# A change to a kernel

A Trainium2 kernel in Tile. Each change is traced through the code before it is run; then its result is given, and at the end why.

## The inputs

From the reference program:

~~~python
D_MODEL = 1024
BATCH = 1
SEQ = 512
DEPTH = 2
ATT_HEAD_DIM = 64
ATT_WIDTH = D_MODEL // 2
ATT_HEADS = ATT_WIDTH // ATT_HEAD_DIM
Q_BLOCK = 128
LRU_WIDTH = D_MODEL
LRU_BLOCK_DIM = 64
LRU_BLOCKS = LRU_WIDTH // LRU_BLOCK_DIM
LRU_CONV = 4
LRU_C = 8.0
RWKV_HEAD_DIM = 64
RWKV_WIDTH = D_MODEL // 2
RWKV_HEADS = RWKV_WIDTH // RWKV_HEAD_DIM
DECAY_LORA = 64
AAA_LORA = 64
GATE_LORA = 128
RWKV_GN_EPS = 64e-5
D_FF = ((8 * D_MODEL // 3 + 127) // 128) * 128
N_BRANCH = 3
N_SUB = 3
N_ADA = 3 * N_SUB
LN_EPS = 1e-5
DEEPNORM_ALPHA = (2 * DEPTH) ** 0.25
DEEPNORM_BETA = (8 * DEPTH) ** -0.25
ATT_COLS = 3 * ATT_WIDTH + ATT_HEADS
LRU_COLS = 2 * LRU_WIDTH
RWKV_COLS = 3 * RWKV_WIDTH + DECAY_LORA + AAA_LORA + GATE_LORA
GATE_COLS = N_BRANCH * D_MODEL
D_IN = ATT_COLS + LRU_COLS + RWKV_COLS + GATE_COLS
kernel_name = "hybrid_fox_rglru_rwkv7_macaron_deepnorm"
~~~

The reference program's inputs, by name, type and shape:

~~~text
x: float32 [1, 512, 1024]
c: float32 [1, 1024]
ada_w: float32 [2, 1024, 9216]
ada_b: float32 [2, 9216]
ln_g: float32 [2, 3, 1024]
ln_b: float32 [2, 3, 1024]
ffn_up: float32 [2, 2, 1024, 5632]
ffn_down: float32 [2, 2, 2816, 1024]
w_in: float32 [2, 1024, 8456]
fox_f_bias: float32 [2, 8]
lru_conv_w: float32 [2, 4, 1024]
lru_conv_b: float32 [2, 1024]
lru_ga_w: float32 [2, 16, 64, 64]
lru_ga_b: float32 [2, 1024]
lru_gx_w: float32 [2, 16, 64, 64]
lru_gx_b: float32 [2, 1024]
lru_lambda: float32 [2, 1024]
rwkv_mu: float32 [2, 1792]
rwkv_w0: float32 [2, 512]
rwkv_w2: float32 [2, 64, 512]
rwkv_a0: float32 [2, 512]
rwkv_a2: float32 [2, 64, 512]
rwkv_g2: float32 [2, 128, 512]
rwkv_k_k: float32 [2, 512]
rwkv_k_a: float32 [2, 512]
rwkv_r_k: float32 [2, 8, 64]
rwkv_gn_w: float32 [2, 512]
rwkv_gn_b: float32 [2, 512]
w_proj_a: float32 [2, 512, 1024]
w_proj_b: float32 [2, 1024, 1024]
w_proj_c: float32 [2, 512, 1024]
w_out: float32 [2, 1024, 1024]
~~~

## The kernel

This version passes the check below. Parts that the changes do not touch are left out, as marked.

~~~python
import math
from contextlib import ExitStack
import concourse.bass as bass
import concourse.tile as tile
from concourse import mybir
from concourse._compat import with_exitstack
from concourse.masks import make_identity
F32 = mybir.dt.float32
F32R = mybir.dt.float32r
AF = mybir.ActivationFunctionType
ALU = mybir.AluOpType
PSUM = bass.MemoryType.PSUM
P = 128
S = 512
D = 1024
DFF = 2816
NT = S // P
KB = D // P
ALPHA = 4 ** 0.25
LN_EPS = 1e-5
U8 = mybir.dt.uint8
I32 = mybir.dt.int32
H = 8
DH = 64
NC = S // 64
WBASE = {"raw": 3, "hi": 4}
WEXT = {"raw": 0, "hi": 5}
BANKS = {"g": 2, "s": 3, "r": 2, "c": 1}
WIDE = {"g": "ggrr", "s": "sssc"}
CHUNKS = (4, 4, 4, 5, 5)
EXPC = math.exp(-0.5)
GN_EPS = 64e-5
LRU_C = 8.0
O_ATT, O_LRU, O_RWKV, O_GATE = 0, 1544, 3592, 5384
VECS = [("lru_conv_w", 32), ("lru_conv_b", 8), ("lru_ga_b", 8), ("lru_gx_b", 8), ("lru_lambda", 8),
        ("rwkv_mu", 14), ("rwkv_w0", 4), ("rwkv_a0", 4), ("rwkv_k_k", 4), ("rwkv_k_a", 4), ("rwkv_r_k", 4),
        ("rwkv_gn_w", 4), ("rwkv_gn_b", 4)]
class Trunk:
    def __init__(self, ctx, tc, a, out):
        self.tc, self.nc, self.a, self.out = tc, tc.nc, a, out
        self.bg = []
        self.n = 0
        self.on_pool = False
        self.wmode, self.wcount = "all", {"raw": -1, "hi": -1}
        self.cp = ctx.enter_context(tc.tile_pool(name="const", bufs=1))
        self.wp = ctx.enter_context(tc.tile_pool(name="weights", bufs=1))
        self.sp = ctx.enter_context(tc.tile_pool(name="small", bufs=3))
        self.pp = ctx.enter_context(tc.tile_pool(name="psum", bufs=1, space=PSUM))
        self.wide, self.turn = True, {"g": -1, "s": -1}
        self.dp = ctx.enter_context(tc.tile_pool(name="spill", bufs=1, space=bass.MemoryType.DRAM))
        self.xs = self.dp.tile([S, D], F32, name="xspill")
        nc, cp = self.nc, self.cp
        self.hhi = cp.tile([P, KB, S], F32R, name="hhi")
        self.hlo = cp.tile([P, KB, S], F32R, name="hlo")
        self.ident = cp.tile([P, P], F32, name="ident")
        make_identity(nc, self.ident)
        self.ones = cp.tile([P, P], F32, name="ones")
        nc.vector.memset(self.ones, 1.0)
        self.mhalf = cp.tile([P, 8], F32, name="mhalf")
        nc.vector.memset(self.mhalf, -0.5)
        self.masks()
    def masks(self):
        nc, cp = self.nc, self.cp
        with self.tc.tile_pool(name="mk", bufs=1) as mp:
            s = mp.tile([P, 64], I32, name="mk_s")
            t = mp.tile([P, 64], I32, name="mk_t")
            x = mp.tile([P, 64], I32, name="mk_x")
            e = mp.tile([P, 64], I32, name="mk_e")
            f = mp.tile([P, 64], I32, name="mk_f")
            nc.gpsimd.iota(s, pattern=[[0, 64]], base=0, channel_multiplier=1)
            nc.gpsimd.iota(t, pattern=[[1, 64]], base=0, channel_multiplier=0)
            nc.vector.tensor_scalar(out=s, in0=s, scalar1=63, scalar2=None, op0=ALU.bitwise_and)
            nc.vector.tensor_tensor(out=x, in0=s, in1=t, op=ALU.bitwise_xor)
            self.mq = cp.tile([P, 6, 64], U8, name="mq")
            self.mt = cp.tile([P, 6, 64], U8, name="mt")
            for l in range(6):
                nc.vector.tensor_scalar(out=e, in0=x, scalar1=l, scalar2=None, op0=ALU.arith_shift_right)
                nc.vector.tensor_scalar(out=e, in0=e, scalar1=1, scalar2=None, op0=ALU.is_equal)
                for pos, m in ((t, self.mq), (s, self.mt)):
                    nc.vector.tensor_scalar(out=f, in0=pos, scalar1=l, scalar2=1, op0=ALU.arith_shift_right,
                                            op1=ALU.bitwise_and)
                    nc.vector.tensor_tensor(out=f, in0=f, in1=e, op=ALU.bitwise_and)
                    nc.vector.tensor_copy(m[:, l, :], f)
            nc.vector.tensor_tensor(out=e, in0=t, in1=s, op=ALU.is_gt)
            nc.vector.tensor_tensor(out=f, in0=t, in1=s, op=ALU.is_ge)
            self.amask = cp.tile([P, 2, P], F32, name="amask")
            for par in range(2):
                r0, a0 = (0, 64) if par == 0 else (64, 0)
                nc.vector.tensor_copy(self.amask[:, par, r0 : r0 + 64], f)
                nc.vector.tensor_copy(self.amask[:, par, a0 : a0 + 64], e)
        self.id64 = cp.tile([P, 64], F32, name="id64")
        nc.vector.tensor_copy(self.id64[0:64], self.ident[0:64, 0:64])
        nc.vector.tensor_copy(self.id64[64:P], self.ident[64:P, 64:P])
        self.hones = cp.tile([P, P], F32, name="hones")
        nc.vector.memset(self.hones, 0.0)
        nc.vector.memset(self.hones[0:64, 0:64], 1.0)
        nc.vector.memset(self.hones[64:P, 64:P], 1.0)
        self.causal = cp.tile([P, P], F32, name="causal")
        nc.vector.memset(self.causal, 0.0)
        nc.gpsimd.affine_select(out=self.causal, in_=self.causal, pattern=[[-1, P]], compare_op=ALU.is_ge,
                                fill=-1e30, base=0, channel_multiplier=1)
    def nm(self, s):
        self.n += 1
        return f"{s}_{self.n}"
    def ps(self, tag):
        if self.wide:
            self.turn[tag] = i = (self.turn[tag] + 1) % 4
            tag = WIDE[tag][i]
        return self.pp.tile([P, 512], F32, tag=tag, bufs=BANKS[tag], name=self.nm("p" + tag))
    def open_res(self):
        self.res = ExitStack()
        self.lp = self.res.enter_context(self.tc.tile_pool(name=self.nm("res"), bufs=1, reuse_waits="tile"))
        self.xt = self.lp.tile([P, NT, D], F32, name=self.nm("xt"))
        self.gb = self.lp.tile([P, D], F32, name=self.nm("gb"))
        self.lng = self.lp.tile([P, D], F32, name=self.nm("lng"))
        self.lnb = self.lp.tile([P, D], F32, name=self.nm("lnb"))
    def slot(self, kind):
        nb, ne = WBASE[kind], WEXT[kind]
        if self.wmode == "base" or not ne:
            return self.wp, nb
        if self.wmode == "ext":
            return self.we, ne
        i = self.wcount[kind] = (self.wcount[kind] + 1) % (nb + ne)
        return (self.wp, nb) if i < nb else (self.we, ne)
    def open_we(self):
        self.wes = ExitStack()
        self.we = self.wes.enter_context(self.tc.tile_pool(name=self.nm("we"), bufs=1, reuse_waits="tile"))
    def raw(self, *aps):
        pool, n = self.slot("raw")
        t = pool.tile([P, 2048], F32, tag="raw", bufs=n, name=self.nm("raw"))
        views, o = [], 0
        for ap in aps:
            k, c = ap.shape[1], ap.shape[2]
            v = t[:, o : o + k * c].rearrange("p (k c) -> p k c", k=k)
            self.nc.sync.dma_start(out=v, in_=ap)
            views.append(v)
            o += k * c
        return views
    def split_w(self, v, pool=None, bufs=None):
        k, c = v.shape[1], v.shape[2]
        if pool is None:
            pool, bufs = self.slot("hi")
        hi = pool.tile([P, k, c], F32R, tag="hi", bufs=bufs, name=self.nm("hi"))
        lo = pool.tile([P, k, c], F32R, tag="lo", bufs=bufs, name=self.nm("lo"))
        self.nc.scalar.activation(hi, v, AF.Copy)
        eng = self.nc.gpsimd if self.on_pool else self.nc.vector
        eng.tensor_tensor(out=lo, in0=v, in1=hi.bitcast(F32), op=ALU.subtract)
        return hi, lo
    def mm3(self, ps, lhi, llo, rhi, rlo, start, stop):
        mm = self.nc.tensor.matmul
        mm(out=ps, lhsT=lhi, rhs=rhi, start=start, stop=False)
        mm(out=ps, lhsT=lhi, rhs=rlo, start=False, stop=False)
        mm(out=ps, lhsT=llo, rhs=rhi, start=False, stop=stop)
    def bg_step(self, n=1):
        for _ in range(n):
            while self.bg:
                try:
                    next(self.bg[0])
                    break
                except StopIteration:
                    self.bg.pop(0)
            if not self.bg:
                return
    def bg_drain(self):
        while self.bg:
            self.bg_step()
    def load_c(self):
        nc = self.nc
        c8 = self.lp.tile([P, D], F32, tag="tmp", bufs=1, name="c8")[0:KB, 0:P]
        nc.sync.dma_start(out=c8, in_=self.a["c"].rearrange("o (k p) -> (o k) p", p=P))
        ps = self.ps("s")
        nc.tensor.transpose(ps[:, 0:KB], c8, self.ident[0:KB, 0:KB])
        self.cact = self.cp.tile([P, KB], F32, name="cact")
        nc.scalar.activation(self.cact, ps[:, 0:KB], AF.Silu)
    def ada(self, l, v, dst, const, op):
        nc = self.nc
        w = self.a["ada_w"][l, :, v * D : (v + 1) * D].rearrange("(k p) f -> p k f", p=P)
        acc = self.wp.tile([P, D], F32, tag="acc", bufs=1, name=self.nm("acc"))
        nc.gpsimd.memset(acc, 0.0)
        nc.sync.dma_start(out=acc[0:1, :], in_=self.a["ada_b"][l : l + 1, v * D : (v + 1) * D])
        for kk in range(KB // 2):
            (r,) = self.raw(w[:, 2 * kk : 2 * kk + 2, :])
            for i in range(2):
                k = 2 * kk + i
                nc.vector.scalar_tensor_tensor(out=acc, in0=r[:, i, :], scalar=self.cact[:, k : k + 1], in1=acc,
                                               op0=ALU.mult, op1=ALU.add)
            yield
        ps = self.ps("s")
        for k in range(KB):
            nc.tensor.matmul(out=ps[:, k : k + 1], lhsT=acc[:, k * P : (k + 1) * P],
                             rhs=self.ones[:, 0:1], start=True, stop=True)
        nc.vector.tensor_scalar(out=dst, in0=ps[:, 0:KB], scalar1=const, scalar2=None, op0=op)
        yield
    def spread(self, g):
        for h in range(2):
            ps = self.ps("s")
            for i in range(4):
                k = 4 * h + i
                self.nc.tensor.matmul(out=ps[:, i * P : (i + 1) * P], lhsT=g[:, k : k + 1].to_broadcast([P, P]),
                                      rhs=self.ident, start=True, stop=True)
            self.nc.vector.tensor_copy(self.gb[:, h * 512 : (h + 1) * 512], ps)
    def col(self, name):
        return self.cp.tile([P, KB], F32, tag=name, bufs=2, name=self.nm(name))
    def rstd(self, ssum, n, eps):
        w = ssum.shape[1]
        v = self.sp.tile([P, w], F32, tag=f"var{w}", bufs=3 if w == 1 else 2, name=self.nm("var"))
        self.nc.vector.tensor_scalar(out=v, in0=ssum, scalar1=1.0 / n, scalar2=eps, op0=ALU.mult, op1=ALU.add)
        r = self.sp.tile([P, w], F32, tag=f"rstd{w}", bufs=3 if w == 1 else 2, name=self.nm("rstd"))
        self.nc.gpsimd.tensor_tensor(out=r, in0=v, in1=self.mhalf[:, 0:w], op=ALU.pow)
        return r
    def stats(self, x, s):
        nc = self.nc
        nm = self.sp.tile([P, 1], F32, tag="nm", name=self.nm("nm"))
        nc.vector.tensor_scalar(out=nm, in0=s, scalar1=-1.0 / D, scalar2=None, op0=ALU.mult)
        junk = self.lp.tile([P, D], F32, tag="xn", bufs=2, name=self.nm("junk"))
        ss = self.sp.tile([P, 1], F32, tag="ss", name=self.nm("ss"))
        nc.scalar.activation(junk, x, AF.Square, bias=nm, accum_out=ss)
        return nm, self.rstd(ss, D, LN_EPS)
    def modulate(self, t, s, sub):
        self.affine(t, self.normed(t, s), *self.mods[sub])
    def normed(self, t, s, tag="s"):
        nc = self.nc
        x = self.xt[:, t, :]
        nm, r = self.stats(x, s)
        nr = self.sp.tile([P, 1], F32, tag="nr", name=self.nm("nr"))
        nc.vector.tensor_tensor(out=nr, in0=nm, in1=r, op=ALU.mult)
        xn = self.lp.tile([P, D], F32, tag="xn", bufs=2, name=self.nm("xn"))
        nc.scalar.activation(xn, x, AF.Identity, bias=nr, scale=r)
        pss = [self.ps(tag), self.ps(tag)]
        for k in range(KB):
            nc.tensor.transpose(pss[k // 4][:, k % 4 * P : (k % 4 + 1) * P], xn[:, k * P : (k + 1) * P], self.ident)
        return pss
    def affine(self, t, pss, sc1, sh, g):
        nc = self.nc
        hf = self.lp.tile([P, KB, P], F32, tag="hf", bufs=1, name=self.nm("hf"))
        for k in range(KB):
            src = pss[k // 4][:, k % 4 * P : (k % 4 + 1) * P]
            if k < 4:
                nc.scalar.activation(hf[:, k, :], src, AF.Identity, bias=sh[:, k : k + 1], scale=sc1[:, k : k + 1])
            else:
                nc.vector.tensor_scalar(out=hf[:, k, :], in0=src, scalar1=sc1[:, k : k + 1],
                                        scalar2=sh[:, k : k + 1], op0=ALU.mult, op1=ALU.add)
        hi = self.hhi[:, :, t * P : (t + 1) * P]
        nc.scalar.activation(hi, hf, AF.Copy)
        nc.vector.tensor_tensor(out=self.hlo[:, :, t * P : (t + 1) * P], in0=hf, in1=hi.bitcast(F32),
                                op=ALU.subtract)
    def load_ln(self, l, s):
        nc = self.nc
        nc.sync.dma_start(out=self.lng, in_=self.a["ln_g"][l, s : s + 1, :].broadcast_to([P, D]))
        nc.sync.dma_start(out=self.lnb, in_=self.a["ln_b"][l, s : s + 1, :].broadcast_to([P, D]))
    def finish(self, t, pss, nxt, add_alpha):
        nc = self.nc
        x = self.xt[:, t, :]
        tmp = self.lp.tile([P, D], F32, tag="tmp", bufs=1, name=self.nm("tmp"))
        s2 = self.sp.tile([P, 2], F32, tag="s2", name=self.nm("s2"))
        for h in range(2):
            c = slice(h * 512, (h + 1) * 512)
            nc.vector.tensor_tensor(out=tmp[:, c], in0=pss[h], in1=self.gb[:, c], op=ALU.mult)
            nc.vector.scalar_tensor_tensor(out=x[:, c], in0=x[:, c], scalar=add_alpha, in1=tmp[:, c],
                                           op0=ALU.mult, op1=ALU.add, accum_out=s2[:, h : h + 1])
        s = self.sp.tile([P, 1], F32, tag="s", name=self.nm("s"))
        nc.vector.tensor_tensor(out=s, in0=s2[:, 0:1], in1=s2[:, 1:2], op=ALU.add)
        nm, r = self.stats(x, s)
        nc.vector.scalar_tensor_tensor(out=tmp, in0=x, scalar=nm, in1=self.lng, op0=ALU.add, op1=ALU.mult)
        s = self.sp.tile([P, 1], F32, tag="s", name=self.nm("s"))
        nc.vector.scalar_tensor_tensor(out=x, in0=tmp, scalar=r, in1=self.lnb, op0=ALU.mult, op1=ALU.add,
                                       accum_out=s)
        if nxt is None:
            nc.sync.dma_start(out=self.out[t * P : (t + 1) * P, :], in_=x)
        else:
            if nxt[1] == 1:
                nc.sync.dma_start(out=self.xs[t * P : (t + 1) * P, :], in_=x)
            self.modulate(t, s, nxt)
    def token_major(self, acc, lhs, rhs, first, last, kbs, by_tile, then=None):
        todo = [(t, k) for t in range(NT) for k in kbs] if by_tile else [(t, k) for k in kbs for t in range(NT)]
        for t, k in todo:
            tk = slice(t * P, (t + 1) * P)
            (ahi, alo), (whi, wlo) = lhs(k), rhs(k)
            for h in range(2):
                c = slice(h * 512, (h + 1) * 512)
                self.mm3(acc[t][h], ahi[:, tk], alo[:, tk], whi[:, 0, c], wlo[:, 0, c], k == first, k == last)
            if by_tile and k == last and t:
                then(t - 1)
        if by_tile:
            then(NT - 1)
    def accumulators(self, early):
        tags = [early] * 2 + ["g" if early == "s" else "s"] * 2
        return [[self.ps(tag), self.ps(tag)] for tag in tags]
    def ffn(self, l, f, sub, nxt):
        nc = self.nc
        up = self.a["ffn_up"][l, f].rearrange("(k p) f -> p k f", p=P)
        down = self.a["ffn_down"][l, f].rearrange("(k p) f -> p k f", p=P)
        with self.tc.tile_pool(name=self.nm("ffn"), bufs=1, reuse_waits="tile") as fp:
            def up_load(b, n):
                u, g = (up[:, :, o + b * P : o + (b + n) * P] for o in (0, DFF))
                if n == 2:
                    (u,), (g,) = self.raw(u), self.raw(g)
                else:
                    u, g = self.raw(u, g)
                return [[r[:, :, i * P : (i + 1) * P] for r in (u, g)] for i in range(n)]
            def up_mm(pss, ws, a, b):
                for ps, w in zip(pss, ws):
                    self.gemm_part(ps, w, a, b)
            def up_act(pss, hi, lo):
                su = fp.tile([P, S], F32, tag="su", bufs=2, name=self.nm("su"))
                nc.scalar.activation(su, pss[0], AF.Silu)
                nc.vector.tensor_tensor(out=su, in0=pss[1], in1=su, op=ALU.mult)
                self.split_act(su, hi, lo)
            b0 = 0
            for c, n in enumerate(CHUNKS):
# ... lines 311 to 314 left out
                ahi = fp.tile([P, n, S], F32R, tag="ahi", name=self.nm("ahi"))
                alo = fp.tile([P, n, S], F32R, tag="alo", name=self.nm("alo"))
                j = 0
                if c == 0:
                    self.wmode = "base"
                    todo = []
                    for i, r in enumerate(up_load(0, 2) + up_load(2, 1)):
                        pss = [self.ps("s" if i == 2 else "g") for _ in range(2)]
                        todo.append((pss, [self.split_w(w) for w in r]))
                        up_mm(*todo[i], 0, 256)
                    for i, (pss, ws) in enumerate(todo):
                        up_mm(pss, ws, 256, S)
                        up_act(pss, ahi[:, i, :], alo[:, i, :])
                    j = 3
                    self.wmode = "all"
                while j < n:
                    m = min(2, n - j)
                    for i, r in enumerate(up_load(b0 + j, m)):
                        pss = [self.ps("g"), self.ps("g")]
                        up_mm(pss, [self.split_w(w) for w in r], 0, S)
                        up_act(pss, ahi[:, j + i, :], alo[:, j + i, :])
                        if c:
                            self.bg_step()
                    j += m
                if c == 0:
                    while (l, sub) not in self.ready:
                        self.bg_step()
                    self.spread(self.mods[l, sub][2])
                if c == 1:
                    self.load_ln(l, sub)
                if last:
                    self.bg_drain()
                    self.wmode = "ext"
                acc = self.accumulators("s" if last else "g")
                ws = []
                for j in range(0, n, 2):
                    m = min(2, n - j)
                    (r,) = self.raw(down[:, b0 + j : b0 + j + m, :])
                    for i in range(m):
                        if last and j + i == WEXT["hi"]:
                            self.wmode = "base"
                        ws.append(self.split_w(r[:, i : i + 1, :]))
                lhs, rhs = (lambda k: (ahi[:, k, :], alo[:, k, :])), (lambda k: ws[k])
                tail = 0 if last else n - 2
                def evict(t):
                    x = self.xt[:, t, :]
                    tmp = self.lp.tile([P, D], F32, tag="tmp", bufs=1, name=self.nm("tmp"))
                    for h in range(2):
                        cc = slice(h * 512, (h + 1) * 512)
                        nc.vector.tensor_tensor(out=tmp[:, cc], in0=acc[t][h], in1=self.gb[:, cc], op=ALU.mult)
                        nc.vector.scalar_tensor_tensor(out=x[:, cc], in0=x[:, cc], scalar=ALPHA if c == 0 else 1.0,
                                                       in1=tmp[:, cc], op0=ALU.mult, op1=ALU.add)
                self.token_major(acc, lhs, rhs, 0, n - 1, range(tail), False)
                self.token_major(acc, lhs, rhs, 0, n - 1, range(tail, n), True,
                                 (lambda t: self.finish(t, acc[t], nxt, 1.0)) if last else evict)
                b0 += n
            self.wmode = "base"
    def load_vecs(self, l):
        nc, cp = self.nc, self.cp
        rows = sum(n for _, n in VECS)
        vcol = cp.tile([P, rows], F32, tag="vcol", bufs=2, name=self.nm("vcol"))
        self.voff = {}
        t = self.lp.tile([P, D], F32, tag="tmp", bufs=1, name=self.nm("vrow"))[0:rows, 0:P]
        o = 0
        for name, n in VECS:
            src = self.a[name][l]
            if name == "lru_conv_w":
                src = src.rearrange("j (n p) -> (j n) p", p=P)
            elif name == "rwkv_r_k":
                src = src.rearrange("(n h) d -> n (h d)", h=2)
            else:
                src = src.rearrange("(n p) -> n p", p=P)
            nc.scalar.dma_start(out=t[o : o + n, :], in_=src)
            self.voff[name] = o
            o += n
        ps = self.ps("s")
        nc.tensor.transpose(ps[:, 0:rows], t, self.ident[0:rows, 0:rows])
        nc.vector.tensor_copy(vcol, ps[:, 0:rows])
        omu = cp.tile([P, 14], F32, tag="omu", bufs=2, name=self.nm("omu"))
        oka = cp.tile([P, 4], F32, tag="oka", bufs=2, name=self.nm("oka"))
        for dst, name, n in ((omu, "rwkv_mu", 14), (oka, "rwkv_k_a", 4)):
            o = self.voff[name]
            nc.vector.tensor_scalar(out=dst, in0=vcol[:, o : o + n], scalar1=-1.0, scalar2=1.0, op0=ALU.mult, op1=ALU.add)
        self.vecs[l] = (vcol, omu, oka)
        yield
    def vec(self, name, i, n=1):
        o = self.voff[name] + i
        return self.vcol[:, o : o + n]
    def softplus_neg(self, y, pool, tag):
        nc = self.nc
        shape = list(y.shape)
        T = lambda n: pool.tile(shape, F32, tag=tag + n, name=self.nm(tag + n))
        e, z, w, p = T("e"), T("z"), T("w"), T("p")
        nc.scalar.activation(e, y, AF.Abs)
        nc.scalar.activation(e, e, AF.Exp, scale=-1.0)
        nc.vector.tensor_scalar(out=z, in0=e, scalar1=2.0, scalar2=None, op0=ALU.add)
        nc.vector.reciprocal(z, z)
        nc.vector.tensor_tensor(out=z, in0=z, in1=e, op=ALU.mult)
        nc.vector.tensor_tensor(out=w, in0=z, in1=z, op=ALU.mult)
        nc.vector.tensor_scalar(out=p, in0=w, scalar1=2.0 / 17, scalar2=2.0 / 15, op0=ALU.mult, op1=ALU.add)
        for k in (13, 11, 9, 7, 5, 3, 1):
            nc.vector.tensor_tensor(out=p, in0=p, in1=w, op=ALU.mult)
            nc.vector.tensor_scalar(out=p, in0=p, scalar1=2.0 / k, scalar2=None, op0=ALU.add)
        nc.vector.tensor_tensor(out=p, in0=p, in1=z, op=ALU.mult)
        nc.vector.tensor_scalar(out=e, in0=y, scalar1=-1.0, scalar2=0.0, op0=ALU.mult, op1=ALU.max)
        nc.vector.tensor_tensor(out=p, in0=p, in1=e, op=ALU.add)
        return p
    def gemm_fm(self, w, ps):
        self.gemm_part(ps, self.split_w(w), 0, S)
    def gemm_part(self, ps, ws, a, b):
        hi, lo = ws
        for k in range(KB):
            self.mm3(ps[:, a:b], hi[:, k, :], lo[:, k, :], self.hhi[:, k, a:b], self.hlo[:, k, a:b], k == 0, k == KB - 1)
    def shift(self, ps, i, dst):
        nc = self.nc
        nc.scalar.activation(dst, ps, AF.Copy, scale=self.omu[:, i : i + 1])
        nc.vector.scalar_tensor_tensor(out=dst[:, 1:S], in0=ps[:, 0 : S - 1], scalar=self.vec("rwkv_mu", i),
                                       in1=dst[:, 1:S], op0=ALU.mult, op1=ALU.add)
    def split_act(self, src, hi, lo):
        self.nc.scalar.activation(hi, src, AF.Copy)
        self.nc.vector.tensor_tensor(out=lo, in0=src, in1=hi.bitcast(F32), op=ALU.subtract)
    def rwkv_pair(self, l, p, rp):
        nc = self.nc
        V = lambda name: self.vec("rwkv_" + name, p)
        Z = lambda n: rp.tile([P, S], F32, tag="z", bufs=7, name=self.nm(n))
        T1 = lambda n, shape: rp.tile(shape, F32, tag=n, bufs=1, name=self.nm(n))
# ... lines 441 to 454 left out
        L = Z("L")
# ... lines 456 to 473 left out
        rn = self.sp.tile([P, 8], F32, tag="rn", bufs=2, name=self.nm("rn"))
# ... lines 475 to 484 left out
        AR = T1("AR", [P, NT, 4, 64])
# ... lines 486 to 495 left out
        pc = self.sp.tile([P, NC], F32, tag="pc", bufs=2, name=self.nm("pc"))
# ... lines 497 to 512 left out
        UV = T1("UV", [P, NC, P])
# ... lines 514 to 520 left out
        KT = T1("KT", [P, NC, P])
# ... lines 522 to 532 left out
        AM = T1("AM", [P, 2, NC, P])
# ... lines 534 to 548 left out
        Q = T1("Q", [P, 8, 64])
        T, Y = (Z(n).rearrange("p (u c) -> p u c", u=8) for n in "TY")
        for m in (Q, T):
            nc.gpsimd.tensor_copy(m, self.id64.unsqueeze(1).to_broadcast([P, 8, 64]))
        HV = ((slice(0, 64), 1, 0), (slice(64, P), 0, 64))
        def xt(half, u):
            r, par, c0 = HV[half]
            return AM[r, u // 4, 2 * (u % 4) + par, c0 : c0 + 64]
        def rounds(lhs, rhs):
            ps = [self.ps("r"), self.ps("r")]
            for u in range(8):
                for half in range(2):
                    r = HV[half][0]
                    mm(out=ps[half][r, u * 64 : (u + 1) * 64], lhsT=lhs(half, u), rhs=rhs(half, u), start=True, stop=True)
            return [ps[half][HV[half][0]].rearrange("p (u c) -> p u c", u=8) for half in range(2)]
        def pred(dst, mask, src):
            for half in range(2):
                r = HV[half][0]
                nc.vector.copy_predicated(dst[r], mask[r].unsqueeze(1).to_broadcast([64, 8, 64]), src[half])
        of = lambda m: (lambda half, u: m[HV[half][0], u, :])
# ... lines 569 to 621 left out
        sm = self.sp.tile([P, 8], F32, tag="gsum", bufs=2, name=self.nm("gsum"))
# ... lines 623 to 628 left out
        sv = self.sp.tile([P, 8], F32, tag="gvar", bufs=2, name=self.nm("gvar"))
# ... lines 630 to 633 left out
        py = self.ps("r")
# ... lines 635 to 637 left out
        act(o, py, AF.Identity, bias=V("gn_b"), scale=V("gn_w"))
# ... lines 639 to 643 left out
    def fox_prelude(self, l, ap):
        nc = self.nc
        (w,) = self.raw(self.w_in[:, :, 1536:1544])
        hi, lo = self.split_w(w)
        fb = ap.tile([P, H], F32, tag="fbias", name=self.nm("fbias"))
# ... lines 649 to 652 left out
        yf = ap.tile([H, S], F32, tag="nF", name=self.nm("yf"))
# ... lines 654 to 657 left out
        y = ap.tile([P, NT, H], F32, tag="fy", name=self.nm("fy"))
        nc.vector.tensor_tensor(out=y, in0=ps[:, 0 : NT * H].rearrange("p (t h) -> p t h", t=NT),
                                in1=fb.unsqueeze(1).to_broadcast([P, NT, H]), op=ALU.add)
        sp = self.softplus_neg(y, ap, "fsp")
# ... lines 662 to 664 left out
        nF = ap.tile([H, S], F32, tag="nF", name=self.nm("nF"))
# ... lines 666 to 669 left out
    def fox_pair(self, l, p, ap):
        nc = self.nc
        mm = nc.tensor.matmul
        qs = ap.tile([P, S], F32, tag="q", bufs=1, name=self.nm("q"))
        ks = ap.tile([P, S], F32, tag="k", bufs=1, name=self.nm("k"))
        vs = ap.tile([P, NT, P], F32, tag="v", bufs=1, name=self.nm("v"))
# ... lines 676 to 679 left out
        vf = ap.tile([P, S], F32, tag="e", bufs=2, name=self.nm("vf"))
# ... lines 681 to 686 left out
        ot = ap.tile([P, NT, P], F32, tag="ot", bufs=1, name=self.nm("ot"))
        for hh in range(2):
# ... lines 689 to 692 left out
            fb = ap.tile([P, S], F32, tag="fb", bufs=1, name=self.nm("fb"))
            nc.scalar.activation(fb, pf, AF.Copy)
            fm = ap.tile([P, NT, P], F32, tag="fm", bufs=1, name=self.nm("fm"))
# ... lines 696 to 698 left out
            for i in range(NT):
# ... lines 700 to 702 left out
                e = ap.tile([P, S], F32, tag="e", bufs=2, name=self.nm("e"))
                m = self.sp.tile([P, 2], F32, tag="mx", name=self.nm("mx"))
# ... lines 705 to 711 left out
                nm = self.sp.tile([P, 1], F32, tag="nmx", name=self.nm("nmx"))
                nc.vector.tensor_scalar(out=nm, in0=last, scalar1=-1.0, scalar2=None, op0=ALU.mult)
                rs = self.sp.tile([P, 1], F32, tag="rsum", name=self.nm("rsum"))
# ... lines 715 to 720 left out
                et = ap.tile([P, S], F32, tag="et", bufs=2, name=self.nm("et"))
# ... lines 722 to 726 left out
                for j in range(i + 1):
                    mm(out=po[:, 0:64], lhsT=et[:, j * P : (j + 1) * P], rhs=vs[:, j, hh * 64 : hh * 64 + 64],
                       start=j == 0, stop=j == i)
                nc.vector.tensor_scalar(out=ot[:, i, hh * 64 : hh * 64 + 64], in0=po[:, 0:64], scalar1=rs, scalar2=None,
                                        op0=ALU.mult)
                yield 0.25 * (i + 1)
        po = self.ps("s")
        for t in range(NT):
            nc.tensor.transpose(po[:, t * P : (t + 1) * P], ot[:, t, :], self.ident)
        nc.scalar.activation(self.aout[:, p, :], po, AF.Copy)
        yield 0.5
    def mix_branches(self, l):
# ... lines 739 to 741 left out
        with self.tc.tile_pool(name=self.nm("rk"), bufs=1, reuse_waits="tile") as rp:
            self.reset = rp.tile([P, S], F32, tag="reset", name=self.nm("reset"))
            nc.gpsimd.memset(self.reset, 1.0)
            nc.gpsimd.memset(self.reset.rearrange("p (c t) -> p c t", c=NC)[:, :, 0:1], 0.0)
            self.lora = rp.tile([P, S], F32, tag="lora", name=self.nm("lora"))
            self.sgl = rp.tile([P, S], F32, tag="sgl", name=self.nm("sgl"))
            self.pend, self.early = {}, {}
            first = (("wl", 0), ("gl", 0), ("k", 0), ("aq", 0))
            for i, key in enumerate(first):
                ps = self.ps("g" if i < 2 else "s")
                self.early[key] = (ps, self.split_w(self.wcols(*key)))
                self.gemm_part(*self.early[key], 0, 256)
            for key in first:
                self.gemm_part(*self.early[key], 256, S)
            for i, dst in ((0, self.lora), (1, self.sgl)):
                self.shift(self.gemm(("wl", "gl")[i], 0), 12 + i, dst)
            nc.scalar.activation(self.lora[0:64, :], self.lora[0:64, :], AF.Tanh)
            nc.scalar.activation(self.sgl, self.sgl, AF.Sigmoid)
            A = (x for p in range(4) for x in self.rwkv_pair(l, p, rp))
            na, steps = 0, 4 * 37
            done, total = 0.0, 4 * 28.0 + 8 * 12.3
            for B in (self.fox(l), self.lru(l)):
                for cost in B:
                    done += cost
                    while na < steps * done / total:
                        next(A, None)
                        na += 1
            for _ in A:
                na += 1
            self.asteps = na
    def rcol(self, key, p):
        o = {"k": O_RWKV + 512, "r": O_RWKV, "v": O_RWKV + 1024, "wl": O_RWKV + 1536, "gl": O_RWKV + 1664,
             "aq": 0, "ak": 512, "av": 1024}[key] + p * P
        return self.w_in[:, :, o : o + P]
    def wcols(self, key, p):
        if (key, p) not in self.pend:
            other = {"k": ("r", p), "aq": ("ak", p), "v": ("v", p + 1), "av": ("av", p + 1), "wl": ("gl", 0)}[key]
            self.pend[key, p], self.pend[other] = self.raw(self.rcol(key, p), self.rcol(*other))
        return self.pend.pop((key, p))
    def gemm(self, key, p):
        if (key, p) in self.early:
            return self.early.pop((key, p))[0]
        ps = self.ps("g")
        self.gemm_part(ps, self.split_w(self.wcols(key, p)), 0, S)
        return ps
    def fox(self, l):
        with self.tc.tile_pool(name=self.nm("at"), bufs=1, reuse_waits="tile") as ap:
            self.fox_prelude(l, ap)
            yield 3.0
            for p in range(4):
                yield from self.fox_pair(l, p, ap)
    def lru(self, l):
        nc = self.nc
        act, tt, stt = nc.scalar.activation, nc.vector.tensor_tensor, nc.vector.scalar_tensor_tensor
        with self.tc.tile_pool(name=self.nm("lru"), bufs=1, reuse_waits="tile") as lp:
            bd = []
            for name in ("lru_ga_w", "lru_gx_w"):
                t = lp.tile([P, KB, P], F32, tag=name, name=self.nm(name))
                nc.gpsimd.memset(t, 0.0)
                src = self.a[name][l].rearrange("(j h) i o -> h i j o", h=2)
                for hh in range(2):
                    r = slice(64 * hh, 64 * hh + 64)
                    nc.scalar.dma_start(out=t[r, :, r], in_=src[hh])
                bd.append(t)
            tiny = lp.tile([P, 1], F32, tag="tiny", name=self.nm("tiny"))
            nc.vector.memset(tiny, 1e-35)
            sp = self.softplus_neg(self.vec("lru_lambda", 0, 8), lp, "lsp")
            cn = lp.tile([P, 8], F32, tag="cn", name=self.nm("cn"))
            nc.vector.tensor_scalar(out=cn, in0=sp, scalar1=-LRU_C, scalar2=None, op0=ALU.mult)
            cpos = lp.tile([P, 8], F32, tag="cpos", name=self.nm("cpos"))
            nc.vector.tensor_scalar(out=cpos, in0=sp, scalar1=LRU_C, scalar2=None, op0=ALU.mult)
            Z = lambda n: lp.tile([P, S], F32, tag="z", bufs=7, name=self.nm(n))
            for j in range(KB):
# ... lines 815 to 827 left out
                pr, pi = self.ps("s"), self.ps("s")
                nc.tensor.matmul(out=pr, lhsT=bd[0][:, j, :], rhs=xc, start=True, stop=True)
                nc.tensor.matmul(out=pi, lhsT=bd[1][:, j, :], rhs=xc, start=True, stop=True)
                r, i, a, th = Z("r"), Z("i"), Z("a"), Z("th")
                act(r, pr, AF.Sigmoid, bias=self.vec("lru_ga_b", j))
# ... lines 833 to 847 left out
    def mix_merge(self, l):
# ... lines 849 to 851 left out
        with self.tc.tile_pool(name=self.nm("mg"), bufs=1, reuse_waits="tile") as mp:
            m = mp.tile([P, KB, S], F32, tag="m", name=self.nm("m"))
            for b, (wp, n, src) in enumerate(br):
                wp = wp[l].rearrange("(k p) f -> p k f", p=P)
                hi = [mp.tile([P, S], F32R, tag="ohi", bufs=8, name=self.nm("ohi")) for k in range(n)]
                lo = [mp.tile([P, S], F32R, tag="olo", bufs=8, name=self.nm("olo")) for k in range(n)]
                for k in range(n):
                    self.split_act(src[:, k, :], hi[k], lo[k])
                for jj in range(0, KB, 2):
                    c2 = slice(jj * P, (jj + 2) * P)
                    (wg,) = self.raw(self.w_in[:, :, O_GATE + b * D + jj * P : O_GATE + b * D + (jj + 2) * P])
                    (wo,) = self.raw(wp[:, :, c2])
                    for i in range(2):
                        j = jj + i
# ... lines 866 to 868 left out
                        g = mp.tile([P, S], F32, tag="gate", bufs=3, name=self.nm("gate"))
# ... lines 870 to 874 left out
                        if b == 0:
                            nc.vector.tensor_tensor(out=m[:, j, :], in0=po, in1=g, op=ALU.mult)
                        else:
                            nc.vector.tensor_tensor(out=g, in0=po, in1=g, op=ALU.mult)
                            nc.vector.tensor_tensor(out=m[:, j, :], in0=m[:, j, :], in1=g, op=ALU.add)
                        self.bg_step()
            for j in range(KB):
                self.split_act(m[:, j, :], self.hhi[:, j, :], self.hlo[:, j, :])
    def mixer(self, l, nxt):
# ... lines 884 to 887 left out
        with self.tc.tile_pool(name=self.nm("mix"), bufs=1, reuse_waits="tile") as self.mp:
            T = lambda n, k: self.mp.tile([P, k, S], F32, tag=n, name=self.nm(n))
# ... lines 890 to 893 left out
        self.open_we()
        self.load_ln(l, 1)
        for t in range(NT):
            nc.scalar.dma_start(out=self.xt[:, t, :], in_=self.xs[t * P : (t + 1) * P, :])
        wo = self.a["w_out"][l].rearrange("(k p) f -> p k f", p=P)
        self.bg_drain()
        self.spread(self.mods[l, 1][2])
        self.wmode = "ext"
        with self.tc.tile_pool(name=self.nm("wx"), bufs=1, reuse_waits="tile") as xp:
            acc = self.accumulators("s")
            ws = []
            for k in range(0, KB, 2):
                (r,) = self.raw(wo[:, k : k + 2, :])
                ws += [self.split_w(r[:, i : i + 1, :], *((xp, KB - WEXT["hi"]) if k + i >= WEXT["hi"] else ()))
                       for i in range(2)]
            self.token_major(acc, lambda k: (self.hhi[:, k, :], self.hlo[:, k, :]), lambda k: ws[k], 0, KB - 1,
                             range(KB), True, lambda t: self.finish(t, acc[t], nxt, ALPHA))
        self.wmode = "base"
    def ada_job(self, l, sub):
        sh, sc1, g = self.col("sh"), self.col("sc1"), self.col("gate")
        yield from self.ada(l, 3 * sub, sh, 0.0, ALU.add)
        yield from self.ada(l, 3 * sub + 1, sc1, 1.0, ALU.add)
        self.mods[l, sub] = (sc1, sh, g)
        yield from self.ada(l, 3 * sub + 2, g, 1.0 if sub == 1 else 0.5, ALU.mult)
        self.ready.add((l, sub))
    def run(self, plan):
        nc = self.nc
        self.mods, self.ready, self.vecs = {}, set(), {}
        self.open_res()
        self.open_we()
        for t in range(NT):
            nc.scalar.dma_start(out=self.xt[:, t, :], in_=self.a["x"][0, t * P : (t + 1) * P, :])
        self.load_c()
        self.bg.append(self.ada_job(*plan[0]))
        pss = []
        for t in range(NT):
            if t == 3:
                while plan[0] not in self.mods:
                    self.bg_step()
            s = self.sp.tile([P, 1], F32, tag="s", name=self.nm("s"))
            nc.vector.tensor_reduce(out=s, in_=self.xt[:, t, :], op=ALU.add, axis=mybir.AxisListType.X)
            if t < 3:
                pss.append(self.normed(t, s, "sgg"[t]))
            else:
                for u in range(3):
                    self.affine(u, pss[u], *self.mods[plan[0]])
                self.modulate(t, s, plan[0])
            if plan[0][1] == 1:
                nc.sync.dma_start(out=self.xs[t * P : (t + 1) * P, :], in_=self.xt[:, t, :])
        if plan[0][1] == 1:
            for _ in self.load_vecs(plan[0][0]):
                pass
        for i, (l, sub) in enumerate(plan):
            nxt = plan[i + 1] if i + 1 < len(plan) else None
            if nxt:
                if nxt[1] == 1:
                    self.bg.append(self.load_vecs(nxt[0]))
                self.bg.append(self.ada_job(*nxt))
            if sub == 1:
                self.wes.close()
                self.res.close()
                self.mixer(l, nxt)
            else:
                self.ffn(l, sub // 2, sub, nxt)
        self.wes.close()
        self.res.close()
_INS = ["x", "c", "ada_w", "ada_b", "ln_g", "ln_b", "ffn_up", "ffn_down", "w_in", "fox_f_bias",
        "lru_conv_w", "lru_conv_b", "lru_ga_w", "lru_ga_b", "lru_gx_w", "lru_gx_b", "lru_lambda",
        "rwkv_mu", "rwkv_w0", "rwkv_w2", "rwkv_a0", "rwkv_a2", "rwkv_g2", "rwkv_k_k", "rwkv_k_a", "rwkv_r_k",
        "rwkv_gn_w", "rwkv_gn_b", "w_proj_a", "w_proj_b", "w_proj_c", "w_out"]
DEPTH = 2
PLAN = [(l, s) for l in range(DEPTH) for s in range(3)]
@with_exitstack
def trunk(ctx: ExitStack, tc: tile.TileContext, a, out, plan=PLAN):
    Trunk(ctx, tc, a, out).run(plan)
def kernel(**inputs):
    import numpy as np
    import concourse.bacc as bacc
    from concourse.bass_utils import run_bass_kernel_spmd
    nc = bacc.Bacc("TRN2", target_bir_lowering=False, num_devices=1)
    arrays, a = {}, {}
    for name in _INS:
        v = np.ascontiguousarray(inputs[name])
        arrays[f"in_{name}_dram"] = v
        a[name] = nc.dram_tensor(f"in_{name}_dram", v.shape, mybir.dt.from_np(v.dtype), kind="ExternalInput").ap()
    out = nc.dram_tensor("out_0_dram", (S, D), F32, kind="ExternalOutput").ap()
    with tile.TileContext(nc) as tc:
        trunk(tc, a, out)
    r = run_bass_kernel_spmd(nc, [arrays], core_ids=[0])
    return r.results[0]["out_0_dram"].reshape(1, S, D)
~~~

## The check

Each version is built for the chip and then run in the instruction-level simulator with its race detector on. The run must end, and the outputs must be finite and agree with the reference within bounds. A version can fail by a data race, a semaphore race, a deadlock, NaN or inf, wrong values, a read of memory that it has not written, or a refusal by the build. The simulator fills memory that was never written with NaN and refuses most reads of bytes that still belong to an earlier tile. Tile gives a tile its slot at its first write; tiles of one tag take their slots in the order in which the code first writes them, while other ready work may be reordered; a deadlock over slots is found when the kernel is built.

## Change 1, to the kernel above

~~~diff
--- before.py
+++ after.py
@@ -58,7 +58,6 @@
         nc.vector.memset(self.ones, 1.0)
         self.mhalf = cp.tile([P, 8], F32, name="mhalf")
         nc.vector.memset(self.mhalf, -0.5)
-        self.masks()
     def masks(self):
         nc, cp = self.nc, self.cp
         with self.tc.tile_pool(name="mk", bufs=1) as mp:
@@ -172,12 +171,14 @@
         nc.tensor.transpose(ps[:, 0:KB], c8, self.ident[0:KB, 0:KB])
         self.cact = self.cp.tile([P, KB], F32, name="cact")
         nc.scalar.activation(self.cact, ps[:, 0:KB], AF.Silu)
-    def ada(self, l, v, dst, const, op):
+    def ada_start(self, l, v, acc):
+        self.nc.gpsimd.memset(acc, 0.0)
+        self.nc.scalar.dma_start(out=acc[0:1, :], in_=self.a["ada_b"][l : l + 1, v * D : (v + 1) * D])
+        return acc
+    def ada(self, l, v, dst, const, op, acc=None):
         nc = self.nc
         w = self.a["ada_w"][l, :, v * D : (v + 1) * D].rearrange("(k p) f -> p k f", p=P)
-        acc = self.wp.tile([P, D], F32, tag="acc", bufs=1, name=self.nm("acc"))
-        nc.gpsimd.memset(acc, 0.0)
-        nc.sync.dma_start(out=acc[0:1, :], in_=self.a["ada_b"][l : l + 1, v * D : (v + 1) * D])
+        acc = self.ada_start(l, v, self.wp.tile([P, D], F32, tag="acc", bufs=1, name=self.nm("acc"))) if acc is None else acc
         for kk in range(KB // 2):
             (r,) = self.raw(w[:, 2 * kk : 2 * kk + 2, :])
             for i in range(2):
@@ -217,8 +218,8 @@
         nc.scalar.activation(junk, x, AF.Square, bias=nm, accum_out=ss)
         return nm, self.rstd(ss, D, LN_EPS)
     def modulate(self, t, s, sub):
-        self.affine(t, self.normed(t, s), *self.mods[sub])
-    def normed(self, t, s, tag="s"):
+        self.affine(t, self.turned(self.normed(t, s), "s"), *self.mods[sub])
+    def normed(self, t, s):
         nc = self.nc
         x = self.xt[:, t, :]
         nm, r = self.stats(x, s)
@@ -226,9 +227,11 @@
         nc.vector.tensor_tensor(out=nr, in0=nm, in1=r, op=ALU.mult)
         xn = self.lp.tile([P, D], F32, tag="xn", bufs=2, name=self.nm("xn"))
         nc.scalar.activation(xn, x, AF.Identity, bias=nr, scale=r)
+        return xn
+    def turned(self, xn, tag):
         pss = [self.ps(tag), self.ps(tag)]
         for k in range(KB):
-            nc.tensor.transpose(pss[k // 4][:, k % 4 * P : (k % 4 + 1) * P], xn[:, k * P : (k + 1) * P], self.ident)
+            self.nc.tensor.transpose(pss[k // 4][:, k % 4 * P : (k % 4 + 1) * P], xn[:, k * P : (k + 1) * P], self.ident)
         return pss
     def affine(self, t, pss, sc1, sh, g):
         nc = self.nc
@@ -909,10 +912,10 @@
             self.token_major(acc, lambda k: (self.hhi[:, k, :], self.hlo[:, k, :]), lambda k: ws[k], 0, KB - 1,
                              range(KB), True, lambda t: self.finish(t, acc[t], nxt, ALPHA))
         self.wmode = "base"
-    def ada_job(self, l, sub):
+    def ada_job(self, l, sub, accs=(None, None)):
         sh, sc1, g = self.col("sh"), self.col("sc1"), self.col("gate")
-        yield from self.ada(l, 3 * sub, sh, 0.0, ALU.add)
-        yield from self.ada(l, 3 * sub + 1, sc1, 1.0, ALU.add)
+        yield from self.ada(l, 3 * sub, sh, 0.0, ALU.add, accs[0])
+        yield from self.ada(l, 3 * sub + 1, sc1, 1.0, ALU.add, accs[1])
         self.mods[l, sub] = (sc1, sh, g)
         yield from self.ada(l, 3 * sub + 2, g, 1.0 if sub == 1 else 0.5, ALU.mult)
         self.ready.add((l, sub))
@@ -921,28 +924,33 @@
         self.mods, self.ready, self.vecs = {}, set(), {}
         self.open_res()
         self.open_we()
-        for t in range(NT):
-            nc.scalar.dma_start(out=self.xt[:, t, :], in_=self.a["x"][0, t * P : (t + 1) * P, :])
+        l, sub = plan[0]
         self.load_c()
-        self.bg.append(self.ada_job(*plan[0]))
+        accs = [self.ada_start(l, 3 * sub + i, self.lp.tile([P, D], F32, tag=tag, bufs=1, name=self.nm("acc")))
+                for i, tag in enumerate(("tmp", "hf"))]
+        for t in range(NT):
+            nc.sync.dma_start(out=self.xt[:, t, :], in_=self.a["x"][0, t * P : (t + 1) * P, :])
         pss = []
         for t in range(NT):
+            s = self.sp.tile([P, 1], F32, tag="s", name=self.nm("s"))
+            junk = self.lp.tile([P, D], F32, tag="xn", bufs=2, name=self.nm("junk"))
+            nc.scalar.activation(junk, self.xt[:, t, :], AF.Copy, accum_out=s)
+            xn = self.normed(t, s)
+            if t < 3:
+                pss.append(self.turned(xn, "sgg"[t]))
+        self.bg.append(self.ada_job(l, sub, accs))
+        while plan[0] not in self.mods:
+            self.bg_step()
+        for t in range(NT):
             if t == 3:
-                while plan[0] not in self.mods:
-                    self.bg_step()
-            s = self.sp.tile([P, 1], F32, tag="s", name=self.nm("s"))
-            nc.vector.tensor_reduce(out=s, in_=self.xt[:, t, :], op=ALU.add, axis=mybir.AxisListType.X)
-            if t < 3:
-                pss.append(self.normed(t, s, "sgg"[t]))
-            else:
-                for u in range(3):
-                    self.affine(u, pss[u], *self.mods[plan[0]])
-                self.modulate(t, s, plan[0])
-            if plan[0][1] == 1:
+                pss.append(self.turned(xn, "s"))
+            self.affine(t, pss[t], *self.mods[plan[0]])
+            if sub == 1:
                 nc.sync.dma_start(out=self.xs[t * P : (t + 1) * P, :], in_=self.xt[:, t, :])
-        if plan[0][1] == 1:
-            for _ in self.load_vecs(plan[0][0]):
+        if sub == 1:
+            for _ in self.load_vecs(l):
                 pass
+        self.masks()
         for i, (l, sub) in enumerate(plan):
             nxt = plan[i + 1] if i + 1 < len(plan) else None
             if nxt:
~~~

### Trace

1. Hunks in order.
 - `__init__`: the call `self.masks()` goes. It wrote const tiles `mq`, `mt`, `amask`, `id64`, `hones`, `causal` and used a short pool `mk`.
 - `ada_start` is new: a gpsimd memset of `acc`, then the `ada_b` row DMA on the scalar queue instead of sync. `ada` takes an optional `acc`; otherwise it takes `wp` tag `acc` as before.
 - `modulate`/`normed`/`turned`: the transposes leave `normed`, which now returns `xn` (tag `xn`, bufs 2); `turned` takes two PSUM tiles.
 - `ada_job`: passes `accs[0]`, `accs[1]` to the first two `ada` calls.
 - `run`: two accumulators in `lp` tags `tmp` and `hf` (bufs 1); `x` loads on sync; row sums by a ScalarE Copy with `accum_out`; all four `normed` before the ada job; affines in a second loop; `self.masks()` before the plan loop.

2. Who reads the masks before they are written? `load_c` reads `self.ident`, `ada` reads `self.ones`, `rstd` reads `self.mhalf`, `turned` reads `self.ident`. All of these are still written in `__init__`. `id64` has its printed read in `rwkv_pair`, inside the mixer. Printed lines of `ffn`, `spread`, `affine` and `finish` name no mask. `run` calls `self.masks()` before the loop over `plan`, so every consumer in the sub-1 stage follows. Parts of the mixer are left out, but they too run after that call.

3. Does opening `mk` late break the pool stack? `res` and `we` are open; `with ... name="mk"` opens on top and closes inside `masks`, before `ffn` opens its own pool. `mk` holds five [128,64] int32 tiles, 1280 bytes per partition, and `ffn` later needs far more in that place: one `ahi` of [P,4,512] is 8192 bytes. The peak is therefore not raised. The const pool already receives tiles after `res` opens, such as `cact` and `vcol`, so late const tiles are of a kind already present, with an unchanged total. The bytes of `mk` pass to the `ffn` pool; the tile accesses to them are tracked by the framework.

4. Tag `tmp`, one slot. The order of first writes is `c8` (sync DMA), then the `accs[0]` memset on gpsimd. `c8` has one reader, `nc.tensor.transpose(ps[:, 0:KB], c8, ...)`, emitted in `load_c` before `ada_start`. The memset waits for that transpose, which waits for `ident` and the `c8` DMA. Neither needs `accs[0]`. No cycle. The next `tmp` tile is in `evict` of `ffn`, long after the ones-matmuls of the first `ada`. Since plan[0] is (0, 0), `load_vecs` does not run earlier.

5. Tag `hf`, one slot. `accs[1]` is [P,1024] F32, 4096 bytes; `hf` is [P,8,128], also 4096. Could an `affine` ask for `hf` while `accs[1]` still has accesses to be emitted? `self.mods[l, sub]` is set only after `yield from self.ada(l, 3 * sub + 1, ...)` has ended, so its eight multiply-adds and eight matmuls are emitted. The `while plan[0] not in self.mods` loop stands before the first `affine`. The slot question closes there.

6. Contents of the accumulators. `ada_start(l, 3 * sub + i, ...)` gives v = 0 and 1; `ada_job` uses v = 0 with `accs[0]` and v = 1 with `accs[1]`. Memset covers all 128 partitions, then row 0 gets the bias; the overlap is a tracked write after write, as both act on one tile. The ones-matmul sums all rows, so bias is counted once. The third `ada` gets `acc=None` and takes `wp`'s tile, calling `ada_start` itself. Both branches of the conditional expression are sound. The DMA is plain F32 from ACT, which the Trainium skill counts as an HWDGE issuer. The reads of `l`, `sub` inside the comprehension find the locals set by `l, sub = plan[0]`.

7. Row sums. `nc.scalar.activation(junk, self.xt[:, t, :], AF.Copy, accum_out=s)`: SBUF to SBUF, F32, free size 1024. The Trainium skill's page on ScalarE activation tables says the accumulator output adds the fp32 results along the free dim, whichever table is read. Copy with default scale gives x, so s is the sum of x, equal to the removed reduce up to rounding. `stats` multiplies by -1/1024. `s` has three slots and is read once per trip, at `nm`.

8. Tag `xn`, two slots, three tiles per trip. t=0: sum junk slot 0, square junk slot 1, `xn` slot 0 (sum junk has only its writer). t=1: sum junk slot 1; the square junk can take slot 1 again, since the sum junk has only its writer, even while `xn` of t=0 holds slot 0. Its transposes are emitted in `turned(xn, "sgg"[t])` in trip 0. t=2: must the first wait for `xn` of t=0 or of t=1? Counting: tiles 0 to 5 are trips 0 and 1, so `xn` of t=1 is tile 5. Tiles 6, 7, 8 each need one free slot; if one of them waits, it is for the transposes of trip 0 or 1, already emitted. Trip 3: the same for tiles 9, 10, 11; if one of them waits, it is for the transposes of an earlier trip, already emitted. Tile 11 is held with no transposes yet; does anything ask for `xn` before them? The ada job and `affine` use no `xn`. The Python variable `xn` still names tile 11 at `if t == 3`. Its readers come before the next user of the tag, in `finish`.

9. PSUM. `s` turns map to s,s,s,c; `g` turns to g,g,r,r. `load_c` takes s bank 0. Trip 0 takes s banks 1, 2; trip 1 takes both g banks; trip 2 takes both r banks. The first `ada` takes c. The second `ada`'s turn wraps to s, the fourth s tile, bank 0, released by the Silu read. In the second loop, trip 3's `turned` takes the fifth and sixth s tiles: the fifth takes bank 0 once the second `ada` is done with it, the sixth one of banks 1 and 2, held by `pss[0]`. `affine(0, ...)` was emitted at t=0, so its reads precede. Its inputs `sh` and `sc1` depend on `ada` results in c and s bank 0, not on banks 1 or 2. No cycle. Seven held or used banks plus the c bank make 8. The transposes each write whole 128-column parts before `affine` reads them.

10. Queues. Sync: `c8`, four x loads into distinct `xt` slices, then `raw` loads over three slots. Each `raw` reuse waits for multiply-adds needing `cact` and the accumulator, which come from PE, ACT and the scalar-queue bias DMAs. Those depend on no later `raw`. Gpsimd: both memsets come before the `pow` operations, then the third `acc` memset after the job's start; its slot is first used there. The order has no backward need.

11. Callers of the changed helpers. `modulate` wraps `turned(..., "s")`, so `finish` gets the same two s tiles as before. Printed callers of `normed` are only `modulate` and `run`. `turned` names `self.nc`, so no local is missing. The t loop applies `affine(t, pss[t], ...)` with `pss` of length 4 at t=3, and its hi/lo slices are distinct.

12. Weighing. The riskiest new accesses are the `accs[1]` tile in the one-slot `hf` tag and the `xn` of tile 3 held across the ada job. The first closes with the `while plan[0] not in self.mods` loop before any `affine`, the second with `pss.append(self.turned(xn, "s"))` before any later `xn` tile. The late masks precede all their users. No fault was found; what remains is a builder rule not visible here. The forecast is a pass.

Verdict before the run: it passes the check (chance of passing: 88 in 100).

### Result

The version passed the check.

## Why change 1 passed

A near version deadlocked:

~~~text
DeadlockException: Deadlock detected!
Tile acc_155_1082 (needed by I-1083, InstMemset from kernel.py::175) is waiting for a slot of tag 'acc' of pool 'weights' (bufs=1); all of that tag's slots are held by acc_67_266.
Tile vrow_113_833 (needed by I-834, InstDMACopy from kernel.py::388) is waiting for a slot of tag 'tmp' of pool 'res_1' (bufs=1); all of that tag's slots are held by acc_8_97.
Tile ps_61_230 (needed by I-231, InstMatmult from kernel.py::191) is waiting for a slot of tag 's' of pool 'psum' (bufs=3); all of that tag's slots are held by ps_19_123, ps_20_124, ps_53_202.
[cut]
~~~

From that version to this one:

~~~diff
--- before.py
+++ after.py
@@ -219,6 +219,6 @@
         return nm, self.rstd(ss, D, LN_EPS)
     def modulate(self, t, s, sub):
-        self.affine(t, self.normed(t, s), *self.mods[sub])
-    def normed(self, t, s, tag="s"):
+        self.affine(t, self.turned(self.normed(t, s), "s"), *self.mods[sub])
+    def normed(self, t, s):
         nc = self.nc
         x = self.xt[:, t, :]
@@ -228,7 +228,9 @@
         xn = self.lp.tile([P, D], F32, tag="xn", bufs=2, name=self.nm("xn"))
         nc.scalar.activation(xn, x, AF.Identity, bias=nr, scale=r)
+        return xn
+    def turned(self, xn, tag):
         pss = [self.ps(tag), self.ps(tag)]
         for k in range(KB):
-            nc.tensor.transpose(pss[k // 4][:, k % 4 * P : (k % 4 + 1) * P], xn[:, k * P : (k + 1) * P], self.ident)
+            self.nc.tensor.transpose(pss[k // 4][:, k % 4 * P : (k % 4 + 1) * P], xn[:, k * P : (k + 1) * P], self.ident)
         return pss
     def affine(self, t, pss, sc1, sh, g):
@@ -934,9 +936,13 @@
             junk = self.lp.tile([P, D], F32, tag="xn", bufs=2, name=self.nm("junk"))
             nc.scalar.activation(junk, self.xt[:, t, :], AF.Copy, accum_out=s)
-            pss.append(self.normed(t, s, "sggs"[t]))
+            xn = self.normed(t, s)
+            if t < 3:
+                pss.append(self.turned(xn, "sgg"[t]))
         self.bg.append(self.ada_job(l, sub, accs))
         while plan[0] not in self.mods:
             self.bg_step()
         for t in range(NT):
+            if t == 3:
+                pss.append(self.turned(xn, "s"))
             self.affine(t, pss[t], *self.mods[plan[0]])
             if sub == 1:
~~~

The weak place is tag `s` while the tiles of `pss[0]` stay held. `WIDE["s"]` is `"sssc"`, so four calls of `self.ps("s")` give three tiles of tag `s` (`bufs` 3) and one of tag `c`. `load_c` takes the first `s` tile and trip 0 the next two. Trip 0's pair is released only by `affine(0, ...)`, which needs `sh` and `sc1` from the two `ada` calls.

Here trip 3 takes no PSUM in the first loop. The first `ada` gets the `c` tile, and the second gets the slot that `load_c`'s Silu frees. `pss.append(self.turned(xn, "s"))` comes after the job's first two `ada` calls and after `affine(0, ...)`, so its two `s` tiles wait only for reads that can run.

The near version called `self.normed(t, s, "sggs"[t])`, which took the `c` tile and `load_c`'s old `s` slot for t=3. The first `ada` then asked for another `s` tile while all three slots were held. The message shows this: `ps_61_230` waits while `ps_19_123`, `ps_20_124` and `ps_53_202` hold the slots. Those wait for affines that need the waiting matmul. The waits on `acc` and `tmp` follow from it.

The deciding rule comes from the code's tag rotation and from the message: the slots of a tag must not all be held for a result that itself needs a slot of that tag.

On a chip. No chip run of this version is shown, and a pass in the simulator leaves that open.

The trace in hindsight. The forecast was right. Step 9 decided it: it counted the `s` turns, gave the first `ada` the `c` bank and the second the slot of `load_c`, and saw that trip 3's tiles are taken after `affine(0, ...)` is emitted. Step 4 is false in "The next `tmp` tile is in `evict` of `ffn`". When the first job ends, `bg_step` pops it and goes straight on to `load_vecs`, whose `vrow` takes `tmp` before `evict`; the near message shows `vrow_113_833` waiting on `acc_8_97`. The conclusion survives, since the first `ada` is emitted before that. Steps 2 and 3 lean partly on left-out mixer and `ffn` lines for the late masks; the pass settles them for the check.

To carry over. When PSUM tiles are held across a background job, list each later request in tag rotation order, and check that the job's own tiles find a slot whose release does not depend on the job's result.
